# A change to a kernel

A Trainium2 kernel in raw Bass. Each change is traced through the code before it is run; then its result is given, and at the end why.

## The inputs

From the reference program:

~~~python
D_MODEL = 1024
BATCH = 1
SEQ = 256
DEPTH = 2
N_HEADS_A = 8
HEAD_DIM_A = 64
D_A = N_HEADS_A * HEAD_DIM_A
ATTN_PATTERNS = ((128, 1), (512, 4), (2048, 16))
ATTN_BLOCK = 128
NUM_BUCKETS = 32
MAX_DISTANCE = 2048
N_HEADS_M = 4
HEAD_DIM_M = 128
D_M = N_HEADS_M * HEAD_DIM_M
CONV_K = 4
MLSTM_CHUNK = 128
P_IN = 3 * D_A + 2 * D_M
D_FF = 2816
N_EXPERTS = 8
TOP_K = 2
D_FF_E = 3584
N_DENSE = (DEPTH + 1) // 2
N_MOE = DEPTH // 2
ALPHA = (2.0 * DEPTH) ** 0.25
BETA = (8.0 * DEPTH) ** -0.25
LN_EPS = 1e-5
CONV_CH = D_MODEL // 4
CONV_WIDTH = 31
MOBA_HEADS = 4
MOBA_HEAD_DIM = D_MODEL // 16
MOBA_WIDTH = MOBA_HEADS * MOBA_HEAD_DIM
MOBA_BLOCK = 256
MOBA_TOPK = 3
MOBA_Q_CHUNK = 64
GLA_HEADS = 4
GLA_WIDTH = D_MODEL // 2
GLA_DV = GLA_WIDTH // GLA_HEADS
GLA_DK = GLA_DV // 2
GLA_GATE_RANK = 16
GLA_TAU = 16.0
GLA_CHUNK = 32
MIX_WIDTH = CONV_CH + MOBA_WIDTH + GLA_WIDTH
FFN_CONV_WIDTH = 3
NORM_EPS = 1e-6
NEG_INF = -1e30
COL_A = 2 * CONV_CH
COL_B = 3 * MOBA_WIDTH
def setup_inputs(seed=0):
    out = dict(first_inputs(seed))
    for name, value in second_inputs(seed + 1).items():
        if name != "x":
            out[name + "_2"] = value
    return out
def setup_inputs(seed=0):
    import zlib
    import numpy as np
    out = dict(_drawn_inputs(seed))
    spreads = {}
    factors = {'b_gate': 8.0,
     'conv_b': 2.947,
     'm_norm_g': 6.485,
     'router_b': 7.921,
     'conv_b_2': 2.705,
     'conv_ln_b_2': 6.216,
     'gla_gate_b_2': 2.734,
     'ffn_conv_b_2': 3.057}
    for name, (base, spread) in spreads.items():
        noise = np.random.default_rng([zlib.crc32(name.encode()), seed]).standard_normal(out[name].shape)
        drawn = base * np.exp(spread * noise) if base else spread * noise
        out[name] = __import__('jax').numpy.asarray(drawn.astype(out[name].dtype))
    for name, factor in factors.items():
        out[name] = (out[name] * factor).astype(out[name].dtype)
    return out
~~~

## The kernel

This version passes the check below. Parts that the changes do not touch are left out, as marked.

~~~python
from contextlib import ExitStack
import numpy as np
import concourse.bass as bass
from concourse import mybir
ALU = mybir.AluOpType
ACT = mybir.ActivationFunctionType
F32 = mybir.dt.float32
F32R = mybir.dt.float32r
BF16 = mybir.dt.bfloat16
I32 = mybir.dt.int32
AX_X = mybir.AxisListType.X
P = 128
TT = 2
S = TT * P
D = 1024
KC = D // P
HALF = 512
NEG = -1e30
ALPHA = 4.0 ** 0.25
# ... lines 20 to 27 left out
D_FF = 2816
E_N, D_FF_E = 8, 3584
CW = 31
HB, HDB = 4, 64
GH, GDK, GDV = 4, 64, 128
# ... lines 33 to 38 left out
UW = KC * 256
STEP = 3
FFC = 256
MIX1_UNITS = 27
DENSE_STEPS = D_FF // FFC
MOE_STEPS = D_FF_E // FFC
LAYER1_UNITS = MIX1_UNITS + STEP * DENSE_STEPS
EXPERT_UNITS = STEP * MOE_STEPS
MIX2_UNITS = 15
LAYER2_UNITS = MIX2_UNITS + STEP * DENSE_STEPS
MOE_UNIT0 = LAYER1_UNITS + MIX1_UNITS
BLOCK2_UNIT0 = 2 * MIX1_UNITS + STEP * DENSE_STEPS + E_N * EXPERT_UNITS
# ... lines 51 to 63 left out
def constants():
    parts = {}
    def put(name, value):
# ... lines 67 to 95 left out
class Count:
    def __init__(self, const, terms=()):
        self.const, self.terms = const, tuple(terms)
    def __add__(self, n):
        if isinstance(n, Count):
            return Count(self.const + n.const, self.terms + n.terms)
        return Count(self.const + n, self.terms)
    def loop(self, register, step):
        return Count(self.const, self.terms + ((register, step),))
    def value(self, scale=1, plus=0):
        out = self.const * scale + plus
        for register, k in self.terms:
            out = register * (k * scale) + out
        return out
    def turns(self, ring):
        assert all(k % ring == 0 for _, k in self.terms)
        return Count(self.const // ring, [(r, k // ring) for r, k in self.terms])
# ... lines 113 to 120 left out
def spread(ap, axis, n):
    ap = ap.unsqueeze(axis)
    shape = list(ap.shape)
    shape[axis] = n
    return ap.to_broadcast(shape)
def build(nc, A, out):
    ctx = ExitStack()
    with ctx:
        def sb(name, shape, dt=F32, scope=None):
            return (scope or ctx).enter_context(nc.sbuf_tensor(name, shape, dt))
        S_ = Signals(nc, ctx)
# ... lines 132 to 144 left out
        zeros = sb("zeros", [32, HALF], BF16)
        stat = sb("stat", [P, 192])
        norm_gb = sb("norm_gb", [P, 2, D])
        K = {}
        def const_tile(name, group, scope=None):
# ... lines 150 to 156 left out
        ident, ones = K["ident"], K["ones"]
        with ExitStack() as b1:
            cst1 = const_tile("cst1", CONST1, b1)
            bias = sb("bias", [P, HA, S], scope=b1)
            with ExitStack() as m1:
# ... lines 162 to 192 left out
                with ExitStack() as s:
                    ga = sb("ga", [P, TT, FFC], scope=s)
                    gm = sb("gm", [P, TT, FFC], scope=s)
            relb = merged[0:BUCKETS, 0, :].rearrange("p (h m) -> p h m", h=HA)
            relrow = merged[0:BUCKETS, 1, 0:HA]
            with ExitStack() as s:
                sa = sb("sa", [P, 2, HALF], scope=s)
# ... lines 200 to 206 stand in the diff
                rb = sb("rb", [P, E_N], scope=s)
                lg = sb("lg", [P, TT, E_N], scope=s)
                cmp2 = sb("cmp2", [P, 2, E_N, E_N], scope=s)
                rt = sb("rt", [P, 6, TT, E_N], scope=s)
        with ExitStack() as b2:
# ... lines 212 to 246 left out
            with ExitStack() as s:
# ... lines 248 to 251 left out
                h2f = sb("h2f", [P, 2, HALF], scope=s)
                h2_hi = sb("h2_hi", [P, 2, 2, S], F32R, scope=s)
                h2_lo = sb("h2_lo", [P, 2, 2, S], F32R, scope=s)
# ... lines 255 to 261 stand in the diff
        def bank(b, *shape):
            n = int(np.prod(shape))
            v = ps[:, b:b + -(-n // HALF), :].rearrange("p b n -> p (b n)")[:, 0:n]
            if len(shape) == 2:
                v = v.rearrange("p (a b) -> p a b", a=shape[0])
# ... lines 267 to 272 stand in the diff
                slot = u.const % RAW
                sp.wait_ge(S_.lo_ready, u.value(plus=1))
                dst = raw[:, slot, 0:width].rearrange("p (k n) -> p k n", k=src.shape[1])
                sp.dma_start(dst, src).then_inc(raw_landed[slot], 16)
            def columns(w, c0, n):
                return w.rearrange("(k p) n -> p k n", p=P)[:, :, c0:c0 + n]
            def feed_forward(u, w13, w2, steps):
                hidden = steps * FFC
                def val(j):
                    return w13[:, 0:hidden].rearrange("(k p) (j n) -> p k j n", p=P, n=FFC)[:, :, j, :]
                def gat(j):
                    return w13[:, hidden:2 * hidden].rearrange("(k p) (j n) -> p k j n", p=P, n=FFC)[:, :, j, :]
                def down(j):
                    return w2.rearrange("(j c p) n -> p j c n", p=P, c=2)[:, j, :, :]
                load(u, val(0), UW)
                load(u + 1, gat(0), UW)
                pairs = (steps - 1) // 2
                with sp.Fori(0, pairs) as i:
                    for q in range(2):
                        at = (u + (2 + STEP * q)).loop(i, 2 * STEP)
                        load(at, val(i * 2 + (1 + q)), UW)
                        load(at + 1, gat(i * 2 + (1 + q)), UW)
                        load(at + 2, down(i * 2 + q), UW)
                for j in range(2 * pairs + 1, steps):
                    at = u + (2 + STEP * (j - 1))
                    load(at, val(j), UW)
                    load(at + 1, gat(j), UW)
                    load(at + 2, down(j - 1), UW)
                load(u + (STEP * steps - 1), down(steps - 1), UW)
            sp.dma_start(cst[:], A["const0"]).then_inc(S_.start_loaded, 16)
            sp.dma_start(cst1[:], A["const1"]).then_inc(S_.start_loaded, 16)
            sp.dma_start(cst_init[:], A["const3"]).then_inc(S_.start_loaded, 16)
            sp.dma_start(onehot_sb[:], A["onehot"]).then_inc(S_.start_loaded, 16)
            sp.dma_start(relrow, A["rel_bias"]).then_inc(S_.start_loaded, 16)
            sp.dma_start(x[:], A["x"][0].rearrange("(t p) d -> p t d", p=P)).then_inc(S_.start_loaded, 16)
            with sp.Fori(0, 2) as L:
# ... lines 309 to 318 left out
                for n, (c0, w) in enumerate(WO_UNITS):
                    load(u + (22 + n), columns(A["w_o"][L], c0, w), KC * w)
                with sp.If(L == 0):
                    feed_forward(Count(MIX1_UNITS), A["ffn_w13"][0], A["ffn_w2"][0], DENSE_STEPS)
                with sp.Else():
# ... lines 324 to 331 stand in the diff
                for n in range(4):
                    load(u + (11 + n), columns(A["w_out_2"][L], 256 * n, 256), UW)
                feed_forward(u + MIX2_UNITS, A["ffn_w_up_2"][L], A["ffn_w_down_2"][L], DENSE_STEPS)
            sp.wait_ge(S_.result_ready, 1)
            sp.dma_start(out[0].rearrange("(t p) d -> p t d", p=P), xn[:]).then_inc(S_.result_stored, 16)
            sp.wait_ge(S_.result_stored, 16)
        @block.gpsimd
        def _(pool):
# ... lines 340 to 349 left out
            def norm_params(g, b, before):
                pool.wait_ge(S_.xn_ready, before)
                pool.dma_start(norm_gb[:, 0, :], over(g, D)).then_inc(S_.norm_loaded, 16)
                if b is not None:
                    pool.dma_start(norm_gb[:, 1, :], over(b, D)).then_inc(S_.norm_loaded, 16)
            pool.wait_ge(S_.bias_done, 1)
            with pool.Fori(0, 2) as L:
# ... lines 357 to 365 left out
                pool.dma_start(norm_gb[:, 0, :], over(A["ln_g"][L, 0], D)).then_inc(S_.norm_loaded, 16)
                pool.dma_start(norm_gb[:, 1, :], over(A["ln_b"][L, 0], D)).then_inc(S_.norm_loaded, 16)
# ... lines 368 to 404 left out
        def _(pe):
            def unit_parts(u, k, n):
                pe.wait_ge(S_.lo_ready, u.value(plus=RAW + 1))
                slot = u.const % SPL
                return [w[:, slot, 0:k * n].rearrange("p (k n) -> p k n", k=k) for w in (w_hi, w_lo)]
            def product(out, lhs, rhs, first, last):
                pe.matmul(out, lhs[0], rhs[0], start=first, stop=False)
                pe.matmul(out, lhs[0], rhs[1], start=False, stop=False)
                return pe.matmul(out, lhs[1], rhs[0], start=False, stop=last)
# ... lines 414 to 439 left out
            def open_sums():
                for b in range(4):
                    pe.matmul(ps[:, b, :], zeros[:, 0:P], zeros[:], start=True, stop=False)
            def close_sums():
                for b in range(4):
                    m = pe.matmul(ps[:, b, :], zeros[:, 0:P], zeros[:], start=False, stop=True)
                m.then_inc(S_.sums_closed, 1)
            def feed_forward(u, steps, count, hh, hl, sig):
                def up(at, b):
                    project_T(at, b)
                def step_up(j, at, odd, dyn):
                    pe.wait_ge(sig["h_ready"], dyn.value(plus=1))
                    up(at, 4 + 2 * odd)
                    up(at + 1, 5 + 2 * odd)
                def down(at, odd, dyn):
                    pe.wait_ge(sig["h_lo_ready"], dyn.value(plus=1))
                    w = unit_parts(at, 2, D)
                    for c in range(2):
                        for t in range(TT):
                            for h in range(2):
                                m = pe_sum(ps[:, 2 * t + h, :], [v[:, odd, c, t * P:(t + 1) * P] for v in (hh, hl)],
                                           [v[:, c, h * HALF:(h + 1) * HALF] for v in w])
                    m.then_inc(S_.unit_used, 1)
                def pe_sum(o, lhs, rhs):
                    return product(o, lhs, rhs, False, False)
                step_up(0, u, 0, count)
                pairs = (steps - 1) // 2
                with pe.Fori(0, pairs) as i:
                    for q in range(2):
                        at = (u + (2 + STEP * q)).loop(i, 2 * STEP)
                        j = (count + (1 + q)).loop(i, 2)
                        step_up(None, at, (1 + q) % 2, j)
                        down(at + 2, q, j + -1)
                for j in range(2 * pairs + 1, steps):
                    at = u + (2 + STEP * (j - 1))
                    step_up(j, at, j % 2, count + j)
                    down(at + 2, (j - 1) % 2, count + (j - 1))
                down(u + (STEP * steps - 1), (steps - 1) % 2, count + (steps - 1))
# ... lines 478 to 506 left out
            def mixer1(L, u):
# ... lines 508 to 629 left out
                transpose_x(merged, L * 12 + 8)
                for n, (c0, w) in enumerate(WO_UNITS):
                    o = [ps[:, 2 * t + c0 // HALF, c0 % HALF:c0 % HALF + w] for t in range(TT)]
# ... lines 633 to 639 stand in the diff
                    for k in range(KC):
# ... lines 641 to 654 stand in the diff
                def bank_free(n):
                    if n >= 4:
                        pe.wait_ge(S_.proj2_out, L * 11 + (n - 3))
# ... lines 658 to 669 left out
                pe.transpose(ps[:, 7, 162:250], rows2[0:88, 2, :], ident[0:88, 0:88]).then_inc(S_.p2_cols_psum, 1)
# ... lines 671 to 766 left out
            pe.transpose(ps[:, 0, 0:P], ident, ident).then_inc(S_.unit_used, SPL)
            pe.wait_ge(S_.relb_ready, 1)
            for h in range(HA):
                m = pe.matmul(ps[:, h, 0:BUCKET_W], relb[:, h, :], onehot_sb[:], start=True, stop=True)
            m.then_inc(S_.bvec_psum, 1)
            pe.wait_ge(S_.bvec_ready, 1)
# ... lines 773 to 787 stand in the diff
        @block.scalar
        def _(act):
            def split(u, width=UW):
                act.wait_ge(raw_landed[u.const % RAW], u.turns(RAW).value(16, 16))
                act.wait_ge(S_.unit_used, u.value(plus=1))
                act.activation(w_hi[:, u.const % SPL, 0:width], raw[:, u.const % RAW, 0:width], ACT.Copy)\
                   .then_inc(S_.hi_ready, 1)
            def split_next(u):
                for n in range(AHEAD):
                    split(u + n)
            def used(u):
                act.wait_ge(S_.unit_used, u.value(plus=SPL + 1))
            def x_parts(count):
                for b in range(4):
                    act.wait_ge(S_.xT_psum, count + b + 1)
                    act.activation(xT_hi[:, 2 * b:2 * b + 2, :], bank(4 + b, 2, S), ACT.Copy).then_inc(S_.xT_hi_ready, 1)
            def y_parts(src, dst, psum, count, done):
                for b in range(2):
                    act.wait_ge(psum, count + b + 1)
                    act.activation(dst[:, 2 * b:2 * b + 2, :], bank(6 + b, 2, S), ACT.Copy).then_inc(done, 1)
# ... lines 808 to 810 left out
            def feed_forward(u, steps, count, hh, sig, gated):
                def step(j, at, odd, dyn, first):
                    if not first:
                        split(at + 1)
                        split(at + 2)
                    gated(at, odd, dyn)
                    split(at + (2 if first else 3))
                    act.wait_ge(sig["h_ready"], dyn.value(plus=3))
                    act.activation(hh[:, odd], sig["h"][:, odd].rearrange("p (c n) -> p c n", c=2), ACT.Copy)\
                       .then_inc(sig["h_hi_ready"], 1)
                step(0, u, 0, count, True)
                pairs = (steps - 1) // 2
                with act.Fori(0, pairs) as i:
                    for q in range(2):
                        step(None, (u + (2 + STEP * q)).loop(i, 2 * STEP), (1 + q) % 2, (count + (1 + q)).loop(i, 2), False)
                for j in range(2 * pairs + 1, steps):
                    step(j, u + (2 + STEP * (j - 1)), j % 2, count + j, False)
            def silu1(at, odd, dyn):
# ... lines 829 to 839 left out
            def mixer1(L, u):
# ... lines 841 to 886 left out
                act.activation(stat[:, 16:24], stat[:, 16:24], ACT.Ln, bias=1.0).then_inc(S_.f_ln, 1)
# ... lines 888 to 891 left out
                act.activation(stat[:, 80:96], stat[:, 80:96], ACT.Exp).then_inc(S_.dexp_ready, 1)
# ... lines 893 to 909 left out
                for n, (c0, w) in enumerate(WO_UNITS):
                    k = n + AHEAD
                    split(u + (22 + k), KC * WO_UNITS[k][1] if k < len(WO_UNITS) else UW)
                layer_norm_root(L * 3 + 2)
                x_parts(L * 12 + 8)
            def layer_norm_root(count):
                square_root(S_.sqrt_in, S_.sqrt_out, count, stat[:, 120:122])
# ... lines 917 to 925 stand in the diff
                def out(n):
                    split(u + (n + AHEAD))
                    used(u + n)
                out(0)
                act.activation(avT[:, :, CW - 1:], bank(0, 2, S), ACT.Copy).then_inc(S_.proj2_out, 1)
# ... lines 931 to 933 left out
                act.activation(cols2[:], ps[:, 7, 0:250], ACT.Copy).then_inc(S_.p2_cols_ready, 1)
                act.wait_ge(S_.g16_psum, L + 1)
                act.activation(gT[:], ps[0:16, 6, 0:S], ACT.Copy).then_inc(S_.g16_ready, 1)
                out(2)
                act.activation(qbT[:], bank(2, 2, S), ACT.Copy).then_inc(S_.proj2_out, 1)
                out(3)
                act.activation(kbT[:], bank(3, 2, S), ACT.Copy).then_inc(S_.proj2_out, 1)
                out(4)
                act.activation(vb[:], bank(0, TT, 256), ACT.Copy).then_inc(S_.proj2_out, 1)
                out(5)
                act.activation(qcT[:], bank(1, 2, S), ACT.Copy, scale=float(GDK) ** -0.5).then_inc(S_.proj2_out, 1)
                out(6)
                act.activation(kcT[:], bank(2, 2, S), ACT.Copy).then_inc(S_.proj2_out, 1)
                out(7)
                act.activation(vc[:, :, 0:256], bank(3, TT, 256), ACT.Copy).then_inc(S_.proj2_out, 1)
# ... lines 949 to 958 left out
                act.activation(vc[:, :, 256:512], bank(0, TT, 256), ACT.Copy).then_inc(S_.proj2_out, 1)
                out(9)
                act.activation(rT[:, 0:2, :], bank(1, 2, S), ACT.Silu).then_inc(S_.proj2_out, 1)
                out(10)
                act.activation(rT[:, 2:4, :], bank(2, 2, S), ACT.Silu).then_inc(S_.proj2_out, 1)
# ... lines 964 to 970 left out
                for h in range(HB):
# ... lines 972 to 974 left out
                    act.activation(pT2[:, h % 2], bank(6 + h % 2, 3, P), ACT.Copy).then_inc(S_.pT2_ready, 1)
                square_root(S_.sqrt2_in, S_.sqrt2_out, L * 5 + 2, stat[:, 112:120])
                act.wait_ge(S_.yb_psum, L + 1)
                act.activation(yA_hi[:, 2:4, :], bank(6, 2, S), ACT.Copy).then_inc(S_.yT2_hi_ready, 1)
                act.wait_ge(S_.kd_psum, L + 1)
                act.activation(kd[:].rearrange("p t c n -> p (t c n)"), ps[:, 0, :], ACT.Copy).then_inc(S_.kd_ready, 1)
# ... lines 981 to 989 left out
                act.activation(yA_hi[:, 0:2, :], cvT[:], ACT.Copy).then_inc(S_.yT2_hi_ready, 1)
                square_root(S_.sqrt2_in, S_.sqrt2_out, L * 5 + 4, rv[:])
                for q in range(2):
                    act.wait_ge(S_.oc_ready, L * 2 + (q + 1))
                    act.activation(yM_hi[:, 2 * q:2 * q + 2, :], oc[:, 2 * q:2 * q + 2, :], ACT.Copy).then_inc(S_.yT2_hi_ready, 1)
# ... lines 995 to 999 left out
            act.activation(stat[:, 0:1], ones[:, 0:1], ACT.Copy).then_inc(S_.hi_ready, RAW)
            act.wait_ge(S_.bvec_psum, 1)
            act.activation(bvec[:], ps[:, :, 0:BUCKET_W], ACT.Copy).then_inc(S_.bvec_ready, 1)
            for n in range(AHEAD):
                split(Count(n))
            with act.Fori(0, 2) as L:
                mixer1(L, Count(0).loop(L, LAYER1_UNITS))
                with act.If(L == 0):
                    feed_forward(Count(MIX1_UNITS), DENSE_STEPS, Count(0), hT_hi, F1, silu1)
# ... lines 1009 to 1021 stand in the diff
                with act.If(L == 0):
                    split_next(at + STEP * DENSE_STEPS)
                with act.Else():
                    act.nop()
            square_root(S_.sqrt2_in, S_.sqrt2_out, 11, stat[:, 120:122])
        @block.vector
        def _(dve):
            def split(u, width=UW):
                dve.wait_ge(S_.hi_ready, u.value(plus=RAW + 1))
                dve.tensor_tensor(w_lo[:, u.const % SPL, 0:width], raw[:, u.const % RAW, 0:width],
                                  w_hi[:, u.const % SPL, 0:width].bitcast(F32), ALU.subtract).then_inc(S_.lo_ready, 1)
            def split_next(u):
                for n in range(AHEAD):
                    split(u + n)
            def used(u):
                dve.wait_ge(S_.unit_used, u.value(plus=SPL + 1))
# ... lines 1038 to 1043 left out
            def y_parts(dst, hi, ready, count, done):
                for b in range(2):
                    dve.wait_ge(ready, count + b + 1)
                    dve.tensor_tensor(dst[:, 2 * b:2 * b + 2, :], bank(6 + b, 2, S), hi[:, 2 * b:2 * b + 2, :].bitcast(F32),
# ... lines 1048 to 1057 stand in the diff
                dve.drain()
                for t in range(TT):
                    dve.bn_aggr(col(146 + 2 * t, 2), col(122 + 12 * t, 12))
# ... lines 1061 to 1077 left out
            def rms_norm(count, norms, done):
# ... lines 1079 to 1082 left out
                dve.tensor_scalar(col(120, 2), col(120, 2), 1.0 / D, RMS_EPS, ALU.mult, ALU.add).then_inc(S_.sqrt2_in, 1)
# ... lines 1084 to 1090 left out
            def feed_forward(u, steps, count, hh, hl, sig, hidden):
                def step(at, odd, dyn, first):
                    if not first:
                        split(at + 1)
                        split(at + 2)
                    hidden(at, odd, dyn)
                    split(at + (2 if first else 3))
                    dve.wait_ge(sig["h_hi_ready"], dyn.value(plus=1))
                    dve.tensor_tensor(hl[:, odd], sig["h"][:, odd].rearrange("p (c n) -> p c n", c=2),
                                      hh[:, odd].bitcast(F32), ALU.subtract).then_inc(sig["h_lo_ready"], 1)
                step(u, 0, count, True)
                pairs = (steps - 1) // 2
                with dve.Fori(0, pairs) as i:
                    for q in range(2):
                        step((u + (2 + STEP * q)).loop(i, 2 * STEP), (1 + q) % 2, (count + (1 + q)).loop(i, 2), False)
                for j in range(2 * pairs + 1, steps):
                    step(u + (2 + STEP * (j - 1)), j % 2, count + j, False)
            def dense_hidden(at, odd, dyn):
# ... lines 1109 to 1124 stand in the diff
                return dve.tensor_tensor(sc, sc, spread(mx, 2, sc.shape[2]), ALU.subtract)
            def mixer1(L, u):
                dve.memset(xmT[:, :, 0:CONV_K - 1], 0.0)
# ... lines 1128 to 1130 left out
                for tile, heads, b, per, step in ((0, range(0, 8), 4, 4, 1), (1, range(0, 4), 6, 2, 2), (1, range(4, 8), 4, 2, 3)):
                    dve.wait_ge(S_.scores1, L * 3 + step)
# ... lines 1133 to 1158 left out
                for t, sc in enumerate((sc0, sc1)):
                    dve.wait_ge(S_.expd1, L * 2 + t + 1)
                    n = P * (t + 1)
                    dve.tensor_tensor(sc[:], sc[:], spread(K["wincount"][:, S - n:S], 1, HA), ALU.mult).then_inc(S_.prob1, 1)
# ... lines 1163 to 1257 left out
                dve.tensor_scalar(col(112, 8), col(112, 8), 1.0 / HDM, LN_EPS, ALU.mult, ALU.add).then_inc(S_.sqrt_in, 1)
# ... lines 1259 to 1267 left out
                def merge(c):
# ... lines 1269 to 1273 left out
                    dve.tensor_tensor(merged[:, :, c * FFC:(c + 1) * FFC], ga[:], gm[:], ALU.add).then_inc(S_.merged_ready, 1)
                    dve.drain()
                for m_, (kind, c) in enumerate(MERGE_UNITS):
                    split(u + (10 + m_ + AHEAD))
                    if kind in ("ga", "gm"):
                        used(u + (10 + m_))
                        i = kind == "gm"
                        dve.tensor_tensor((ga, gm)[i][:], bank(4 + gates % 4, TT, FFC),
                                          spread(bg[:, int(i), c * FFC:(c + 1) * FFC], 1, TT), ALU.add).then_inc(S_.gate_lin, 1)
# ... lines 1283 to 1287 left out
                    elif c and kind == "m":
                        used(u + (10 + m_))
                        merge(2)
                x_parts(L * 12 + 4)
                for n, (c0, w) in enumerate(WO_UNITS):
# ... lines 1293 to 1298 stand in the diff
                dve.wait_ge(S_.router_loaded, 32)
                dve.tensor_copy(rw_hi[:], rw_raw[:])
                dve.drain()
                dve.tensor_tensor(rw_lo[:], rw_raw[:], rw_hi[:].bitcast(F32), ALU.subtract).then_inc(S_.rw_split, 1)
# ... lines 1303 to 1305 left out
                for t in range(TT):
# ... lines 1307 to 1314 left out
                    dve.reduce_sum(rt[:, 1, t, :], cmp2[:, 0], AX_X)
                    dve.reduce_max(rt[:, 2, t, 0:1], lg[:, t, :], AX_X)
                    dve.drain()
# ... lines 1318 to 1323 stand in the diff
                dve.reduce_sum(col(100, 2), rt[:, 0], AX_X)
                dve.drain()
                dve.reciprocal(col(100, 2), col(100, 2))
# ... lines 1327 to 1338 stand in the diff
                x_parts(L * 8 + 24)
                for n in (0, 1):
                    split(u + (n + AHEAD))
# ... lines 1342 to 1437 left out
                for n in range(NCH - 1):
                    dve.wait_ge(S_.ds_psum, L * (NCH - 1) + (n + 1))
                    for c in range(2):
                        for half in range(2):
                            rows = slice(64 * half, 64 * half + 64)
                            add = bank(3 + n % 2, 2, S)[rows, c, half * GDV:(half + 1) * GDV]
# ... lines 1444 to 1489 left out
            def conv_ffn(L):
                def hidden(at, odd, dyn):
# ... lines 1492 to 1505 left out
                    dve.wait_ge(S_.ua_ready, dyn.value(plus=1))
                    columns(u_a, c_a[:, odd], 0).then_inc(S_.ca_ready, 1)
                    dve.wait_ge(S_.ug_ready, dyn.value(plus=1))
                    columns(u_g, c_g, 22)
                    dve.drain()
                    dve.wait_ge(S_.silu2_ready, dyn.value(plus=1))
# ... lines 1512 to 1515 left out
            dve.memset(stat[:, 1:2], 0.0).then_inc(S_.h1_ready, 2)
            dve.memset(stat[:, 2:3], 0.0).then_inc(S_.h2_ready, 2)
            dve.memset(stat[:, 3:4], 0.0).then_inc(S_.lo_ready, RAW)
            dve.wait_ge(S_.start_loaded, 96)
            dve.tensor_copy(relb, spread(relrow, 2, P)).then_inc(S_.relb_ready, 1)
            dve.wait_ge(S_.bias_loaded, 16 * HA)
            dve.tensor_tensor(bias[:], bias[:], spread(K["winmask"], 1, HA), ALU.add).then_inc(S_.bias_done, 1)
            dve.memset(stat[:, 4:5], 0.0).then_inc(S_.xn_ready, 1)
            for n in range(AHEAD):
                split(Count(n))
            with dve.Fori(0, 2) as L:
                mixer1(L, Count(0).loop(L, LAYER1_UNITS))
# ... lines 1528 to 1544 stand in the diff
                with dve.If(L == 0):
# ... lines 1546 to 1552 stand in the diff
            rms_norm(11, 80, S_.result_ready)
_OUTS = [((1, S, D), "float32")]
def kernel(**inputs):
# ... lines 1556 to 1562 left out
    A = {name: nc.dram_tensor(f"in_{name}", a.shape, mybir.dt.from_np(a.dtype), kind="ExternalInput").ap()
         for name, a in arrays.items()}
# ... lines 1565 to 1568 left out
~~~

## The check

Each version is built for the chip and then run in the instruction-level simulator with its race detector on. The run must end, and the outputs must be finite and agree with the reference within bounds. A version can fail by a data race, a semaphore race, a deadlock, NaN or inf, wrong values, a read of memory that it has not written, or a refusal by the build. The simulator fills memory that was never written with NaN and refuses most reads of bytes that still belong to an earlier tile.

## Change 1, to the kernel above

~~~diff
--- before.py
+++ after.py
@@ -200,7 +200,16 @@
                 hf = sb("hf", [P, 2, HALF], scope=s)
                 hT_hi = sb("hT_hi", [P, 2, 2, S], F32R, scope=s)
                 hT_lo = sb("hT_lo", [P, 2, 2, S], F32R, scope=s)
-                gateb = sb("gateb", [P, E_N, S], scope=s)
+                slot_of = sb("slot_of", [P, TT, 2 * E_N + 1], scope=s)
+                gate_of = sb("gate_of", [P, TT, 2 * E_N + 1], scope=s)
+                pick = sb("pick", [P, TT, P], scope=s)
+                pick_gate = sb("pick_gate", [P, TT, P], scope=s)
+                put = sb("put", [P, TT, P], scope=s)
+                xg_hi = sb("xg_hi", [P, KC, P], F32R, scope=s)
+                xg_lo = sb("xg_lo", [P, KC, P], F32R, scope=s)
+                eo = sb("eo", [P, D], scope=s)
+                y_sum = sb("y_sum", [P, TT, D], scope=s)
+                passes_sb = sb("passes_sb", [1, 1], I32, scope=s)
                 rw_raw = sb("rw_raw", [P, KC, E_N], scope=s)
                 rw_hi = sb("rw_hi", [P, KC, E_N], F32R, scope=s)
                 rw_lo = sb("rw_lo", [P, KC, E_N], F32R, scope=s)
@@ -255,7 +264,6 @@
         ps = ctx.enter_context(nc.psum_tensor("ps", [P, 8, HALF], F32))
         raw_landed = [ctx.enter_context(nc.semaphore(f"raw_landed{i}")) for i in range(RAW)]
         block = ctx.enter_context(nc.Block())
-        gcols = sa[:].rearrange("p b (e t n) -> p b e t n", e=2, t=TT)
         yb, qgT, kgT, kdT, sTm = vb, qcT, laT, cumT, dm
         F1 = {"h": hf, "h_ready": S_.h1_ready, "h_hi_ready": S_.h1_hi_ready, "h_lo_ready": S_.h1_lo_ready}
         F2 = {"h": h2f, "h_ready": S_.h2_ready, "h_hi_ready": S_.h2_hi_ready, "h_lo_ready": S_.h2_lo_ready}
@@ -267,6 +275,8 @@
             if len(shape) == 3:
                 v = v.rearrange("p (a b c) -> p a b c", a=shape[0], b=shape[1])
             return v
+        def block2_units(passes):
+            return Count(MOE_UNIT0, [(passes, E_N * EXPERT_UNITS)])
         @block.sync
         def _(sp):
             def load(u, src, width):
@@ -324,8 +334,16 @@
                     with sp.Fori(0, E_N) as e:
                         feed_forward(Count(MOE_UNIT0).loop(e, EXPERT_UNITS), A["exp_w13"][0][e], A["exp_w2"][0][e],
                                      MOE_STEPS)
+            sp.wait_ge(S_.passes_ready, 1)
+            passes = sp.value_load(passes_sb[0:1, 0:1], min_val=1, max_val=2)
+            with sp.If(passes == 2):
+                with sp.Fori(0, E_N) as e:
+                    feed_forward(Count(MOE_UNIT0 + E_N * EXPERT_UNITS).loop(e, EXPERT_UNITS), A["exp_w13"][0][e],
+                                 A["exp_w2"][0][e], MOE_STEPS)
+            with sp.Else():
+                sp.nop()
             with sp.Fori(0, 2) as L:
-                u = Count(BLOCK2_UNIT0).loop(L, LAYER2_UNITS)
+                u = block2_units(passes).loop(L, LAYER2_UNITS)
                 w_in = A["w_in_2"][L]
                 for n, c0 in enumerate(IN2_COLS):
                     load(u + n, columns(w_in, c0, 256), UW)
@@ -633,7 +651,6 @@
                     project_tok(u + (22 + n), o, x_chunks, w)
                 pe.wait_ge(S_.xn_ready, L * 2 + 2)
                 transpose_x(x, L * 12 + 12)
-                open_sums()
             def router():
                 pe.wait_ge(S_.rw_split, 1)
                 for t in range(TT):
@@ -641,14 +658,84 @@
                         m = product(ps[:, 4, 8 * t:8 * t + 8], [v[:, k, t * P:(t + 1) * P] for v in (xT_hi, xT_lo)],
                                     [v[:, k, :] for v in (rw_hi, rw_lo)], k == 0, k == KC - 1)
                 m.then_inc(S_.logits_psum, 1)
-                for q in range(4):
-                    pe.wait_ge(S_.gcols_ready, q + 1)
-                    for e in range(2):
+                pe.wait_ge(S_.chosen_ready, 1)
+                chosen = rt[:, 1]
+                pe.matmul(ps[:, 5, 0:8], K["before"], chosen[:, 0], start=True, stop=True)
+                pe.matmul(ps[:, 5, 8:16], K["before"], chosen[:, 1], start=True, stop=False)
+                pe.matmul(ps[:, 5, 8:16], ones, chosen[:, 0], start=False, stop=True)
+                pe.matmul(ps[:, 5, 16:24], ones, chosen[:, 0], start=True, stop=False)
+                pe.matmul(ps[:, 5, 16:24], ones, chosen[:, 1], start=False, stop=True).then_inc(S_.slots_psum, 1)
+            def experts(passes):
+                def dispatch(n):
+                    pe.wait_ge(S_.pick_ready, n.value(plus=1))
+                    for k in range(KC):
                         for t in range(TT):
-                            m = pe.matmul(ps[:, 4 + q, e * S + t * P:e * S + (t + 1) * P], gcols[:, q % 2, e, t, :], ident,
+                            m = pe.matmul(bank(0, KC, P)[:, k, :], x[:, t, k * P:(k + 1) * P], pick[:, t, :],
+                                          start=t == 0, stop=t == TT - 1)
+                    m.then_inc(S_.xg_psum, 1)
+                def up(at, half):
+                    w = unit_parts(at, KC, FFC)
+                    for k in range(KC):
+                        m = product(ps[:, (6, 2)[half], 0:FFC], [v[:, k, :] for v in (xg_hi, xg_lo)],
+                                    [v[:, k, :] for v in w], k == 0, k == KC - 1)
+                    m.then_inc(S_.unit_used, 1)
+                def hidden_T(n):
+                    pe.wait_ge(S_.he_ready, n.value(plus=1))
+                    for c in range(2):
+                        m = pe.transpose(ps[:, 7, c * P:(c + 1) * P], hf[:, 0, c * P:(c + 1) * P], ident)
+                    m.then_inc(S_.heT_psum, 1)
+                def down(at, n):
+                    pe.wait_ge(S_.heT_lo_ready, n.value(plus=1))
+                    w = unit_parts(at, 2, D)
+                    for c in range(2):
+                        for h in range(2):
+                            m = product(ps[:, 4 + h, :], [v[:, 0, 0, c * P:(c + 1) * P] for v in (hT_hi, hT_lo)],
+                                        [v[:, c, h * HALF:(h + 1) * HALF] for v in w], False, False)
+                    m.then_inc(S_.unit_used, 1)
+                def step(at, n):
+                    pe.wait_ge(S_.silue_ready, n.value(plus=1))
+                    up(at, 0)
+                    hidden_T(n + -1)
+                    up(at + 1, 1)
+                dispatch(Count(0))
+                pe.wait_ge(S_.xg_lo_ready, 1)
+                with pe.Fori(0, passes * E_N) as e:
+                    item = Count(0).loop(e, 1)
+                    u, n = Count(MOE_UNIT0).loop(e, EXPERT_UNITS), Count(0).loop(e, MOE_STEPS)
+                    for t in range(TT):
+                        m = pe.transpose(ps[:, 7, S + t * P:S + (t + 1) * P], pick_gate[:, t, :], ident)
+                    m.then_inc(S_.put_psum, 1)
+                    pe.wait_ge(S_.xg_lo_ready, e + 1)
+                    for h in range(2):
+                        pe.matmul(ps[:, 4 + h, :], zeros[:, 0:P], zeros[:], start=True, stop=False)
+                    pe.wait_ge(S_.silue_ready, n.value(plus=1))
+                    up(u, 0)
+                    pe.wait_ge(S_.y_added, e + 1)
+                    up(u + 1, 1)
+                    pairs = (MOE_STEPS - 1) // 2
+                    with pe.Fori(0, pairs) as i:
+                        for q in range(2):
+                            at = (u + (2 + STEP * q)).loop(i, 2 * STEP)
+                            j = (n + (1 + q)).loop(i, 2)
+                            step(at, j)
+                            down(at + 2, j + -1)
+                    assert 2 * pairs + 2 == MOE_STEPS
+                    at, j = u + (2 + STEP * 2 * pairs), n + (MOE_STEPS - 1)
+                    step(at, j)
+                    dispatch(item + 1)
+                    down(at + 2, j + -1)
+                    hidden_T(j)
+                    down(at + 3, j)
+                    for h in range(2):
+                        m = pe.matmul(ps[:, 4 + h, :], zeros[:, 0:P], zeros[:], start=False, stop=True)
+                    m.then_inc(S_.eo_psum, 1)
+                    pe.wait_ge(S_.eo_ready, e * 2 + 2)
+                    pe.wait_ge(S_.put_ready, e + 1)
+                    for t in range(TT):
+                        for h in range(2):
+                            m = pe.matmul(ps[:, 2 * t + h, :], put[:, t, :], eo[:, h * HALF:(h + 1) * HALF],
                                           start=True, stop=True)
-                    m.then_inc(S_.gateb_psum, 1)
-                pe.wait_ge(S_.gateb_ready, 4)
+                    m.then_inc(S_.y_psum, 1)
             def mixer2(L, u):
                 pe.wait_ge(S_.xn_ready, L * 2 + 6)
                 transpose_x(xn, L * 8 + 28)
@@ -773,15 +860,16 @@
             with pe.Fori(0, 2) as L:
                 mixer1(L, Count(0).loop(L, LAYER1_UNITS))
                 with pe.If(L == 0):
+                    open_sums()
                     feed_forward(Count(MIX1_UNITS), DENSE_STEPS, Count(0), hT_hi, hT_lo, F1)
+                    close_sums()
                 with pe.Else():
                     router()
-                    with pe.Fori(0, E_N) as e:
-                        feed_forward(Count(MOE_UNIT0).loop(e, EXPERT_UNITS), MOE_STEPS,
-                                     Count(DENSE_STEPS).loop(e, MOE_STEPS), hT_hi, hT_lo, F1)
-                close_sums()
+                    pe.wait_ge(S_.passes_ready, 1)
+                    experts(pe.value_load(passes_sb[0:1, 0:1], min_val=1, max_val=2))
+            passes = pe.value_load(passes_sb[0:1, 0:1], min_val=1, max_val=2)
             with pe.Fori(0, 2) as L:
-                u = Count(BLOCK2_UNIT0).loop(L, LAYER2_UNITS)
+                u = block2_units(passes).loop(L, LAYER2_UNITS)
                 mixer2(L, u)
                 feed_forward(u + MIX2_UNITS, DENSE_STEPS, Count(0).loop(L, DENSE_STEPS), h2_hi, h2_lo, F2)
                 close_sums()
@@ -917,9 +1005,42 @@
             def router():
                 act.wait_ge(S_.rexp_in, 1)
                 act.activation(rt[:, 0], rt[:, 0], ACT.Exp).then_inc(S_.rexp_out, 1)
-                for q in range(4):
-                    act.wait_ge(S_.gateb_psum, q + 1)
-                    act.activation(gateb[:, 2 * q:2 * q + 2, :], bank(4 + q, 2, S), ACT.Copy).then_inc(S_.gateb_ready, 1)
+            def experts(passes):
+                def tokens(n):
+                    act.wait_ge(S_.xg_psum, n.value(plus=1))
+                    act.activation(xg_hi[:], bank(0, KC, P), ACT.Copy).then_inc(S_.xg_hi_ready, 1)
+                def silu(at, odd):
+                    used(at)
+                    act.activation(sa[:, odd, 0:FFC], ps[:, 6, 0:FFC], ACT.Silu).then_inc(S_.silue_ready, 1)
+                def hidden_part(n):
+                    act.wait_ge(S_.heT_psum, n.value(plus=1))
+                    act.activation(hT_hi[:, 0, 0, :], ps[:, 7, 0:S], ACT.Copy).then_inc(S_.heT_hi_ready, 1)
+                def step(at, odd, n):
+                    split(at + 1)
+                    split(at + 2)
+                    silu(at, odd)
+                    hidden_part(n + -1)
+                    split(at + 3)
+                act.activation(stat[:, 5:6], ones[:, 0:1], ACT.Copy).then_inc(S_.silue_ready, 1)
+                tokens(Count(0))
+                with act.Fori(0, passes * E_N) as e:
+                    item = Count(0).loop(e, 1)
+                    u, n = Count(MOE_UNIT0).loop(e, EXPERT_UNITS), Count(0).loop(e, MOE_STEPS)
+                    act.wait_ge(S_.put_psum, e + 1)
+                    act.activation(put[:], bank(7, 4, P)[:, 2:4, :], ACT.Copy).then_inc(S_.put_ready, 1)
+                    silu(u, 0)
+                    split(u + 2)
+                    pairs = (MOE_STEPS - 1) // 2
+                    with act.Fori(0, pairs) as i:
+                        for q in range(2):
+                            step((u + (2 + STEP * q)).loop(i, 2 * STEP), (1 + q) % 2, (n + (1 + q)).loop(i, 2))
+                    at, j = u + (2 + STEP * 2 * pairs), n + (MOE_STEPS - 1)
+                    step(at, 1, j)
+                    tokens(item + 1)
+                    hidden_part(j)
+                    split_next(u + EXPERT_UNITS)
+                    act.wait_ge(S_.eo_psum, e + 1)
+                    act.activation(eo[:, 0:HALF], ps[:, 4, :], ACT.Copy).then_inc(S_.eo_ready, 1)
             def mixer2(L, u):
                 square_root(S_.sqrt2_in, S_.sqrt2_out, L * 5 + 1, stat[:, 120:122])
                 x_parts(L * 8 + 24)
@@ -1009,13 +1130,12 @@
                     split_next(Count(LAYER1_UNITS))
                 with act.Else():
                     router()
-                    with act.Fori(0, E_N) as e:
-                        at = Count(MOE_UNIT0).loop(e, EXPERT_UNITS)
-                        feed_forward(at, MOE_STEPS, Count(DENSE_STEPS).loop(e, MOE_STEPS), hT_hi, F1, silu1)
-                        split_next(at + EXPERT_UNITS)
+                    act.wait_ge(S_.passes_ready, 1)
+                    experts(act.value_load(passes_sb[0:1, 0:1], min_val=1, max_val=2))
                 square_root(S_.sqrt_in, S_.sqrt_out, L * 3 + 3, stat[:, 120:122])
+            passes = act.value_load(passes_sb[0:1, 0:1], min_val=1, max_val=2)
             with act.Fori(0, 2) as L:
-                u = Count(BLOCK2_UNIT0).loop(L, LAYER2_UNITS)
+                u = block2_units(passes).loop(L, LAYER2_UNITS)
                 mixer2(L, u)
                 at = u + MIX2_UNITS
                 feed_forward(at, DENSE_STEPS, Count(0).loop(L, DENSE_STEPS), h2_hi, F2, conv2)
@@ -1048,10 +1168,11 @@
                                       ALU.subtract).then_inc(done, 1)
             def col(a, n=1):
                 return stat[:, a:a + n]
+            def add_to_x():
+                for t in range(TT):
+                    dve.scalar_tensor_tensor(x[:, t, :], x[:, t, :], ALPHA, bank(2 * t, D), ALU.mult, ALU.add)
+                dve.drain()
             def layer_norm(count, norms):
-                for t in range(TT):
-                    dve.scalar_tensor_tensor(x[:, t, :], x[:, t, :], ALPHA, bank(2 * t, D), ALU.mult, ALU.add)
-                dve.drain()
                 for t in range(TT):
                     for h in range(2):
                         dve.bn_stats(col(122 + 12 * t + 6 * h, 6), x[:, t, h * HALF:(h + 1) * HALF])
@@ -1109,16 +1230,6 @@
                 dve.wait_ge(S_.silu1_ready, dyn.value(plus=1))
                 used(at + 1)
                 dve.tensor_tensor(hf[:, odd], sa[:, odd], ps[:, 5 + 2 * odd, :], ALU.mult).then_inc(S_.h1_ready, 1)
-            def expert_hidden(e):
-                def hidden(at, odd, dyn):
-                    dve.wait_ge(S_.silu1_ready, dyn.value(plus=1))
-                    used(at + 1)
-                    dve.tensor_tensor(hf[:, odd], sa[:, odd], ps[:, 5 + 2 * odd, :], ALU.mult)
-                    dve.drain()
-                    h = hf[:, odd].rearrange("p (c n) -> p c n", c=2)
-                    g = gateb[:, bass.ds(e, 1), :].rearrange("p o n -> p (o n)")
-                    dve.tensor_tensor(h, h, spread(g, 1, 2), ALU.mult).then_inc(S_.h1_ready, 1)
-                return hidden
             def less_max(sc, mx):
                 dve.reduce_max(mx, sc, AX_X)
                 dve.drain()
@@ -1293,6 +1404,7 @@
                     k = n + AHEAD
                     split(u + (22 + k), KC * WO_UNITS[k][1] if k < len(WO_UNITS) else UW)
                 used(u + (MIX1_UNITS - 1))
+                add_to_x()
                 layer_norm(L * 3 + 2, L * 64 + 32)
                 x_parts(L * 12 + 8)
             def router():
@@ -1318,6 +1430,7 @@
                     dve.tensor_scalar(rt[:, 1, t, :], rt[:, 1, t, :], 2.0, None, ALU.is_lt)
                     m = dve.tensor_scalar(rt[:, 0, t, :], lg[:, t, :], rt[:, 2, t, 0:1], None, ALU.subtract)
                 m.then_inc(S_.rexp_in, 1)
+                dve.memset(stat[:, 6:7], 0.0).then_inc(S_.chosen_ready, 1)
                 dve.wait_ge(S_.rexp_out, 1)
                 dve.tensor_tensor(rt[:, 0], rt[:, 0], rt[:, 1], ALU.mult)
                 dve.drain()
@@ -1327,12 +1440,74 @@
                 dve.drain()
                 dve.tensor_tensor(rt[:, 0], rt[:, 0], spread(col(100, 2), 2, E_N), ALU.mult)
                 dve.drain()
-                for q in range(4):
-                    if q >= 2:
-                        dve.wait_ge(S_.gateb_psum, q - 1)
-                    for e in range(2):
-                        m = dve.tensor_copy(gcols[:, q % 2, e], spread(rt[:, 0, :, 2 * q + e], 2, P))
-                    m.then_inc(S_.gcols_ready, 1)
+                for b in range(2):
+                    dve.tensor_copy(gate_of[:, :, b * E_N:(b + 1) * E_N], rt[:, 0])
+                dve.wait_ge(S_.slots_psum, 1)
+                dve.tensor_tensor(rt[:, 3], rt[:, 1], bank(5, TT, E_N), ALU.mult)
+                dve.tensor_scalar(rt[:, 4], rt[:, 1], 4.0 * S, -4.0 * S, ALU.mult, ALU.add)
+                dve.reduce_max(col(102), ps[:, 5, 16:24], AX_X)
+                dve.drain()
+                dve.tensor_tensor(slot_of[:, :, 0:E_N], rt[:, 3], rt[:, 4], ALU.add)
+                dve.tensor_scalar(passes_sb[:], stat[0:1, 102:103], float(P), 1.0, ALU.is_gt, ALU.add).then_inc(S_.passes_ready, 1)
+                dve.drain()
+                dve.tensor_scalar(slot_of[:, :, E_N:2 * E_N], slot_of[:, :, 0:E_N], float(P), None, ALU.subtract)
+                dve.memset(slot_of[:, :, 2 * E_N:], -1.0)
+                dve.memset(gate_of[:, :, 2 * E_N:], 0.0)
+                dve.tensor_scalar(y_sum[:], x[:], ALPHA, None, ALU.mult).then_inc(S_.y_added, 1)
+                dve.drain()
+            def experts(passes):
+                def tokens_of(n):
+                    at = n.value()
+                    for t in range(TT):
+                        s = slot_of[:, t, bass.ds(at, 1)]
+                        dve.tensor_scalar(pick[:, t, :], K["iota"], s, None, ALU.is_equal)
+                        m = dve.tensor_scalar(pick_gate[:, t, :], K["iota"], s, gate_of[:, t, bass.ds(at, 1)],
+                                              ALU.is_equal, ALU.mult)
+                    m.then_inc(S_.pick_ready, 1)
+                def tokens(n):
+                    dve.wait_ge(S_.xg_hi_ready, n.value(plus=1))
+                    dve.tensor_tensor(xg_lo[:], bank(0, KC, P), xg_hi[:].bitcast(F32), ALU.subtract).then_inc(S_.xg_lo_ready, 1)
+                def hidden(at, odd):
+                    used(at + 1)
+                    dve.tensor_tensor(hf[:, 0, 0:FFC], sa[:, odd, 0:FFC], ps[:, 2, 0:FFC], ALU.mult).then_inc(S_.he_ready, 1)
+                def hidden_part(n):
+                    dve.wait_ge(S_.heT_hi_ready, n.value(plus=1))
+                    dve.tensor_tensor(hT_lo[:, 0, 0, :], ps[:, 7, 0:S], hT_hi[:, 0, 0, :].bitcast(F32), ALU.subtract)\
+                       .then_inc(S_.heT_lo_ready, 1)
+                def step(at, odd, n):
+                    split(at + 1)
+                    split(at + 2)
+                    hidden_part(n + -1)
+                    split(at + 3)
+                    dve.wait_ge(S_.silue_ready, n.value(plus=2))
+                    hidden(at, odd)
+                tokens_of(Count(0))
+                tokens(Count(0))
+                with dve.Fori(0, passes * E_N) as e:
+                    item = Count(0).loop(e, 1)
+                    u, n = Count(MOE_UNIT0).loop(e, EXPERT_UNITS), Count(0).loop(e, MOE_STEPS)
+                    split(u + 2)
+                    dve.wait_ge(S_.silue_ready, n.value(plus=2))
+                    hidden(u, 0)
+                    dve.wait_ge(S_.put_psum, e + 1)
+                    tokens_of(item + 1)
+                    pairs = (MOE_STEPS - 1) // 2
+                    with dve.Fori(0, pairs) as i:
+                        for q in range(2):
+                            step((u + (2 + STEP * q)).loop(i, 2 * STEP), (1 + q) % 2, (n + (1 + q)).loop(i, 2))
+                    at, j = u + (2 + STEP * 2 * pairs), n + (MOE_STEPS - 1)
+                    step(at, 1, j)
+                    tokens(item + 1)
+                    hidden_part(j)
+                    split_next(u + EXPERT_UNITS)
+                    dve.wait_ge(S_.eo_psum, e + 1)
+                    dve.tensor_copy(eo[:, HALF:], ps[:, 5, :]).then_inc(S_.eo_ready, 1)
+                    dve.wait_ge(S_.y_psum, e + 1)
+                    dve.tensor_tensor(y_sum[:].rearrange("p t n -> p (t n)"), y_sum[:].rearrange("p t n -> p (t n)"),
+                                      bank(0, TT * D), ALU.add).then_inc(S_.y_added, 1)
+                dve.drain()
+                dve.tensor_copy(x[:], y_sum[:])
+                dve.drain()
             def mixer2(L, u):
                 rms_norm(L * 5 + 1, L * 32 + 16, S_.xn_ready)
                 dve.memset(avT[:, :, 0:CW - 1], 0.0)
@@ -1528,17 +1703,16 @@
                 with dve.If(L == 0):
                     feed_forward(Count(MIX1_UNITS), DENSE_STEPS, Count(0), hT_hi, hT_lo, F1, dense_hidden)
                     split_next(Count(LAYER1_UNITS))
+                    dve.wait_ge(S_.sums_closed, 1)
+                    add_to_x()
                 with dve.Else():
                     router()
-                    with dve.Fori(0, E_N) as e:
-                        at = Count(MOE_UNIT0).loop(e, EXPERT_UNITS)
-                        feed_forward(at, MOE_STEPS, Count(DENSE_STEPS).loop(e, MOE_STEPS), hT_hi, hT_lo, F1, expert_hidden(e))
-                        split_next(at + EXPERT_UNITS)
-                dve.wait_ge(S_.sums_closed, L + 1)
+                    experts(dve.value_load(passes_sb[0:1, 0:1], min_val=1, max_val=2))
                 layer_norm(L * 3 + 3, L * 64 + 64)
             dve.wait_ge(S_.const2_loaded, 16)
+            passes = dve.value_load(passes_sb[0:1, 0:1], min_val=1, max_val=2)
             with dve.Fori(0, 2) as L:
-                u = Count(BLOCK2_UNIT0).loop(L, LAYER2_UNITS)
+                u = block2_units(passes).loop(L, LAYER2_UNITS)
                 mixer2(L, u)
                 at = u + MIX2_UNITS
                 feed_forward(at, DENSE_STEPS, Count(0).loop(L, DENSE_STEPS), h2_hi, h2_lo, F2, conv_ffn(L))
@@ -1546,7 +1720,7 @@
                     split_next(at + STEP * DENSE_STEPS)
                 with dve.Else():
                     dve.nop()
-                dve.wait_ge(S_.sums_closed, L + 3)
+                dve.wait_ge(S_.sums_closed, L + 2)
                 for t in range(TT):
                     dve.tensor_tensor(x[:, t, :], x[:, t, :], bank(2 * t, D), ALU.add)
                 dve.drain()
~~~

### Trace

1. Hunks in order.
- Buffers, scope `s`: `gateb` out. `slot_of`, `gate_of`, `pick`, `pick_gate`, `put`, `xg_hi/lo`, `eo`, `y_sum`, `passes_sb` in. `gcols` out.
- `block2_units`: unit index 87 + 336·passes.
- sync: waits `passes_ready`, loads the register, may stream the experts a second time.
- PE: `open_sums`/`close_sums` move to L == 0. The router counts tokens in bank 5. `experts` uses banks 0-7.
- ACT: `experts` replaces the gate copies.
- DVE: `add_to_x` split from `layer_norm`; slots, `passes_sb`, `experts`; `sums_closed` waits become 1 and L+2.

2. Unit arithmetic. `EXPERT_UNITS` = 42, `LAYER1_UNITS` = 60, `MOE_UNIT0` = 87, old `BLOCK2_UNIT0` = 54+33+336 = 423 = 87+336·1. Do ring slots survive taking `u.const` as 87 instead of 423? `turns` asserts divisibility of every step, and the existing steps 6, 42, 48 and 60 limit RAW to a divisor of 6. 336 is 6·56, so `const % RAW` is unchanged. SPL meets the same steps, through `% SPL`. With 2 passes sync streams 87..422 in the L loop, then 423..758 in the `If`; block 2 starts at 759 on all four engines.

3. Split order over one expert. Units u, u+1 are split by the previous `split_next`, or for the first expert by the last two splits of `mixer1`'s `WO_UNITS` loop. Then `split(u + 2)`; step 1 (at=u+2) splits u+3, u+4, u+5; step 13 (at=u+38) splits u+39..u+41; `split_next(u + 42)` follows. ACT and DVE agree and PE consumes in that order, so `hi_ready` and `lo_ready` keep their meaning.

4. Router. `chosen_ready` rides on a memset two instructions after the last `is_lt`. Does it cover the write of `rt[:, 1]`? The queue is strict FIFO by the Trainium skill's PSUM page, but issue order alone is not completion. Its VectorE page says the next op does not start until the 8-stage pipe empties, yet warns that this is not a visibility fence for a direct same-engine read. Here the subtract and the memset intervene, then a semaphore crossing to PE. A small residue remains. Bank 5's three groups run one after another on disjoint columns; a later start clears bits only after the earlier group is finished.

5. Slots. Chosen: rank + 0; unchosen: 0 - 1024. Indices 8..15 hold slot-128; 16 holds -1. Counts reach at most 256, so `passes` is 1 or 2. The last prefetch uses index 8 or 16, inside width 17. `K["before"]`, `K["iota"]` and the Signals class are in left-out lines; they are not judged. `stat` columns 5, 6 and 102 have no other printed writer.

6. First trip, e=0. PE `dispatch(0)` waits `pick_ready` 1, fills banks 0-1, `xg_psum`=1. ACT copies, DVE subtracts, `xg_lo_ready`=1. PE puts transposes in bank 7 columns 256-511 and opens banks 4-5. Old readers of 4 and 5 (logits, slots) precede `passes_ready` in DVE order, on which PE waited. `silue_ready` begins at 1, so `up(u, 0)` goes; `y_added` is 1, so bank 2 may be written. DVE waits `silue_ready` 2, then `used(u+1)`.

7. Does `hidden_T(0)` collide in bank 7 with ACT's read of `put`? It waits `he_ready` 1, which DVE raises only after `silue_ready` 2, which ACT raises after the put copy. Ordered.

8. Middle trip, step j. `up(at,0)` waits `silue_ready` n+1, so silu j-1 has left bank 6. `hidden_T(n + -1)` waits `he_ready`, so DVE has left bank 2 before `up(at + 1, 1)`. DVE rewrites `hf` after `heT_hi_ready`, which follows the transpose. ACT rewrites `hT_hi` after `heT_psum`, and PE issues `hidden_T(j)` after `down(j-1)`; matmuls complete in program order. `sa[:, odd]` is rewritten two steps later; PE's preceding `hidden_T(j-2)` has already waited for the DVE reader.

9. Cycle test with the tightest ring, SPL=2: `split(u+5)` needs u+3 used, which needs `hidden_T(0)`, which needs only DVE `hidden(u,0)`. `split(u+6)` needs down 0, fed by `hidden_part(0)` ahead of it on both engines. `split(u+43)` needs u+41, fed by `hidden_part(j)` ahead of it. No loop of waits appears.

10. End of an item. `dispatch(item + 1)` rewrites banks 0-1: DVE's old read ended before `y_added` e+1. `xg_hi` is rewritten after `xg_psum` e+2, behind every `up`. Could the y matmuls overwrite banks 0-1 while the next tokens are copied? PE waits `eo_ready` 2e+2; both eo copies follow `tokens(item + 1)` on their engines. `y_sum` reads banks 0-3 before `y_added` e+2, and the next item writes only 4-7 before that wait. `pick` and `pick_gate` are rewritten after `put_psum` e+1, which follows `dispatch(e)`. `put` and `eo` are rewritten behind the next PE semaphores, after the old y matmuls.

11. Last trip, e=7 or 15. DVE waits `y_psum`, adds, drains, copies to `x`, drains. The final dispatch read of `x` precedes that `y_psum` in PE order. `y_sum` started as ALPHA·x, so the total matches the old sum.

12. Removed waits. `gateb_ready` guarded banks 4-7; `eo_ready`, `heT_lo_ready` and `silue_ready` now do. `sums_closed` rises to 1 in L=0, then 2 and 3 in block 2: the waits 1 and L+2 fit. Whether the pool reads `sums_closed` is left out.

13. `passes_sb` lives in scope `s`, yet PE, ACT and DVE load it after the first L loop, when block 2 tensors may cover those bytes. ACT loads it before the `square_root` that DVE's rms norm needs. sync loads it before block 2 units land. PE loads it after its last `y_psum`, and DVE's `memset(avT...)` has no printed wait on that load. An overlap needs an early block 2 tensor at that offset; `passes_sb` sits after bias and about 40 KB of this scope. The offsets are left out, so a possible race remains.

14. Space: added 136+136+3·1024+3·4096+8192+4 = 23828 B, removed 8192, net about 15.6 KB; the total cannot be formed. New operands are legal by the printed rules: one PSUM tensor input per VectorE op, fp32 PSUM writes, matmul widths up to 512. The register-offset pointer scalar is not forbidden by the Trainium skill's VectorE pages.

15. Nothing printed forces a failure. The riskiest access is the y matmul over banks 0-1, closed by `pe.wait_ge(S_.eo_ready, e * 2 + 2)`; the residual risks are the late `passes_sb` load, space and left-out constants. A pass is forecast.

Verdict before the run: it passes the check (chance of passing: 70 in 100).

### Result

The version passed the check.

## Why change 1 passed

A near version failed with a data race:

~~~text
PsumBankConflict: PSUM bank conflict (core 0): Activation READ(ps) and the earlier PE WRITE(ps) both use PSUM bank 6, partitions 0-31, and nothing orders them: the earlier instruction is PE instruction #4283 and engine Activation is only synchronized with PE instructions through #4264.
Prior Instruction I-3299 :  PE Matmult out=[dt.float32@ps_set+3328:[[4096, 128], [1, 256]]] in=[dt.float32r@w_hi_set+3584:[[6144, 128], [1, 256]], dt.float32r@xg_hi_set+768:[[1024, 128], [1, 128]]] start_tensor_calc=False stop_tensor_calc=False tile_size=(128, 128) tile_position=(0, 0) 
[cut]
~~~

From that version to this one:

~~~diff
--- before.py
+++ after.py
@@ -669,5 +669,4 @@
                 def dispatch(n):
                     pe.wait_ge(S_.pick_ready, n.value(plus=1))
-                    pe.wait_ge(S_.y_added, n.value(plus=1))
                     for k in range(KC):
                         for t in range(TT):
@@ -678,5 +677,5 @@
                     w = unit_parts(at, KC, FFC)
                     for k in range(KC):
-                        m = product(ps[:, 6, half * FFC:(half + 1) * FFC], [v[:, k, :] for v in (xg_hi, xg_lo)],
+                        m = product(ps[:, (6, 2)[half], 0:FFC], [v[:, k, :] for v in (xg_hi, xg_lo)],
                                     [v[:, k, :] for v in w], k == 0, k == KC - 1)
                     m.then_inc(S_.unit_used, 1)
@@ -712,4 +711,5 @@
                     pe.wait_ge(S_.silue_ready, n.value(plus=1))
                     up(u, 0)
+                    pe.wait_ge(S_.y_added, e + 1)
                     up(u + 1, 1)
                     pairs = (MOE_STEPS - 1) // 2
@@ -1470,5 +1470,5 @@
                 def hidden(at, odd):
                     used(at + 1)
-                    dve.tensor_tensor(hf[:, 0, 0:FFC], sa[:, odd, 0:FFC], ps[:, 6, FFC:2 * FFC], ALU.mult).then_inc(S_.he_ready, 1)
+                    dve.tensor_tensor(hf[:, 0, 0:FFC], sa[:, odd, 0:FFC], ps[:, 2, 0:FFC], ALU.mult).then_inc(S_.he_ready, 1)
                 def hidden_part(n):
                     dve.wait_ge(S_.heT_hi_ready, n.value(plus=1))
~~~

The easiest place to break is the gate half of each expert step. `silu` waits only `used(at)`, the completion of `up(at, 0)`, then reads `ps[:, 6, 0:FFC]`. PE goes on to `up(at + 1, 1)` without waiting for that read.

In the near version both halves lay in bank 6. The message shows a PE write at offset 3328 = 6·512 + 256, the gate columns. Its operands `xg_hi`+768 and `w_hi`+3584 are k = 6 of slot 1. Activation was synchronized only through #4264, and #4283 is 19 later, which fits the hi·hi product for k = 6 right after the last `up(u, 0)` matmul. The message does not name the Activation read, but the write to slot 1 is `up(u + 1, 1)`, and `silu` is the only Activation line of `experts` that reads bank 6. Disjoint columns do not help: by the message and the Trainium skill's PSUM page, a conflict is judged by bank and quadrant.

The line that keeps this version right is `product(ps[:, (6, 2)[half], 0:FFC], ...)`, with DVE's matching `ps[:, 2, 0:FFC]`. Bank 2 also holds the y sums, so `pe.wait_ge(S_.y_added, e + 1)` stands before `up(u + 1, 1)`. That same wait precedes `dispatch(item + 1)` and so covers banks 0 and 1. The wait inside `dispatch` had to go: for `dispatch(item + 1)` it asked for `y_added` e + 2, which DVE raises only after the y matmuls that PE issues after that dispatch, so it could never have been met. `silue_ready` orders the next write of bank 6, and `he_ready` through `hidden_T` the next write of bank 2.

The trace in hindsight. The forecast was right. Steps 6, 8 and 10 decided it: the `y_added` wait before bank 2, `silue_ready` for bank 6, `he_ready` for bank 2, and `y_added` again for banks 0-1. None asked whether PE's gate matmuls could run during `silu`'s read of bank 6, the fault reported for the near version; step 8 treats the banks as separate without saying that this is the guard.

Step 9's SPL=2 was a guess; the 6144-element row in the message implies three slots of 2048. Steps 5, 12, 13 and 14 left doubts on hidden lines. In this check the pass settles constants and space, and shows that no late `passes_sb` race was reported; the chip was not run.

To carry over. When two matmul outputs share a PSUM bank and another engine reads the first as soon as it is done, check that the second's matmuls wait for that read or use another bank. After moving an output to a bank, check who last read that bank.
